# A change to a kernel

A Trainium2 kernel in raw Bass. Each change is traced through the code before it is run; then its result is given, and at the end why.

## The inputs

From the reference program:

~~~python
D_MODEL = 1024
BATCH = 1
SEQ = 1024
DEPTH = 1
D_MIX = D_MODEL
N_BRANCH = 3
LRU_HEADS = 4
LRU_BLOCK = D_MIX // LRU_HEADS
LRU_CONV_WIDTH = 4
LRU_C = 8.0
HGRN_HEADS = 8
HGRN_DK = D_MIX // HGRN_HEADS
HGRN_DV = D_MIX // HGRN_HEADS
HGRN_CHUNK = 64
GATE_CLIP = 30.0
CONF_WIDTH = 31
MEM_LEN = 256
XA_HEADS = 4
XA_HEAD_DIM = D_MODEL // XA_HEADS
D_FF = 4 * D_MODEL
EPS = 1e-6
IN_SPLIT_SIZES = (D_MIX, D_MIX,
                  D_MIX, D_MIX, D_MIX, D_MIX,
                  D_MIX, D_MIX,
                  N_BRANCH * D_MODEL)
N_IN = sum(IN_SPLIT_SIZES)
kernel_name = "hybrid_rglru_hgrn2_conformer_block"
~~~

The reference program's inputs, by name, type and shape:

~~~text
x: float32 [1, 1024, 1024]
mem: float32 [1, 256, 1024]
hgrn_lower_bounds: float32 [1, 1024]
norm_pre_mix: float32 [1, 1024]
norm_post_mix: float32 [1, 1024]
w_in: float32 [1, 1024, 11264]
lru_conv_w: float32 [1, 4, 1024]
lru_conv_b: float32 [1, 1024]
lru_wx: float32 [1, 4, 256, 256]
lru_bx: float32 [1, 1024]
lru_wa: float32 [1, 4, 256, 256]
lru_ba: float32 [1, 1024]
lru_lambda: float32 [1, 1024]
hgrn_norm_g: float32 [1, 128]
conf_dw_w: float32 [1, 31, 1024]
conf_dw_b: float32 [1, 1024]
conf_ln_g: float32 [1, 1024]
conf_ln_b: float32 [1, 1024]
w_branch: float32 [1, 3, 1024, 1024]
w_mix_out: float32 [1, 1024, 1024]
norm_pre_xa: float32 [1, 1024]
norm_post_xa: float32 [1, 1024]
mem_norm_g: float32 [1, 1024]
xa_wq: float32 [1, 1024, 1024]
xa_wkv: float32 [1, 1024, 2048]
xa_wo: float32 [1, 1024, 1024]
norm_pre_mlp: float32 [1, 1024]
norm_post_mlp: float32 [1, 1024]
mlp_w1: float32 [1, 1024, 4096]
mlp_w2: float32 [1, 4096, 1024]
~~~

## The kernel

This version passes the check below. Parts that the changes do not touch are left out, as marked.

~~~python
from contextlib import ExitStack
import concourse.bass as bass
from concourse import mybir
F32 = mybir.dt.float32
F32R = mybir.dt.float32r
U8 = mybir.dt.uint8
ACT = mybir.ActivationFunctionType
ALU = mybir.AluOpType
AX_X = mybir.AxisListType.X
P = 128
D = 1024
T = 1024
M = 256
KB = D // P
# ... lines 15 to 26 left out
XA_SCALE = float(D // XA_HEADS) ** -0.5
# ... lines 28 to 40 left out
N_GATE = N_HG + 4 * KB
N_BR = N_GATE + 3 * KB
N_MIX = N_BR + 2 * 3 * KB
# ... lines 44 to 47 left out
W_BR = N_BR
# ... lines 49 to 53 left out
BR_ORDER = ((0, 0), (1, 0), (0, 1), (1, 1), (2, 0), (2, 1))
# ... lines 55 to 60 left out
    def at(self, ins):
        ins.then_inc(self.sem, 1)
        self.k += 1
        return self.base + self.k
# ... lines 65 to 67 left out
        self.per, self.start, self.before = per, start, self.base + self.k
    def body(self, i):
        self.base, self.k = self.before + (i - self.start) * self.per, 0
    def end(self, n):
        assert self.k == self.per, (self.k, self.per)
        self.base, self.k = self.before + (n - self.start) * self.per, 0
def runs(eng, n, peel=1):
    yield from range(peel)
    with eng.Fori(peel, n) as i:
        yield i
def first(i):
    return type(i) is int and i == 0
def build(nc, xT, memT, wall, lru_gates, params, masks, ident_in, out):
    with ExitStack() as ctx:
        def sem(name):
            return ctx.enter_context(nc.semaphore(name))
        def sems(name, n=2):
            return [sem(f"{name}{i}") for i in range(n)]
        origin = -(-nc.sbuf_base // 64) * 64
        def at(name, offset, shape, dt=F32):
            return nc.alloc_sbuf_tensor_at(name, shape, dt, offset=origin + offset)
        ROW = T * 4
        HROW = HALF * 4
        ident = at("ident", 0, [P, P])
        ones = at("ones", 512, [P, P])
        par = at("par", 1472, [P, KB, NP])
        der = at("der", 1472 + 4 * KB * NP, [P, 16, KB])
        small = at("small", 1472 + 4 * KB * NP + 512, [P, 16])
        WGT = 1472 + 4 * KB * NP + 512 + 64
        w_raw = at("w_raw", WGT, [P, 2, KB, P])
        w_hi = at("w_hi", WGT + 2 * ROW, [P, 2, KB, P], F32R)
        w_lo = at("w_lo", WGT + 4 * ROW, [P, 2, KB, P], F32R)
        w_kv = at("w_kv", WGT + 2 * ROW, [P, 4, KB, P])
        KV_SLOT = (0, 2, 1, 3)
        M0 = N_CONF // 2
        HT = WGT + 6 * ROW
        h_hi = at("h_hi", HT, [P, KB, T], F32R)
        h_lo = at("h_lo", HT + KB * ROW, [P, KB, T], F32R)
        xsq = at("xsq", HT + 14 * ROW, [P, 2, T])
        CONV = HT + 16 * ROW
        PAD = CW - 1
        UB = (T + PAD + 2) * 4
        ub = [at(f"ub{p}", CONV + p * UB, [P, T + PAD]) for p in range(2)]
        sigb = at("sigb", CONV + 2 * UB, [P, T])
        cout = at("cout", CONV + 2 * UB + 3 * ROW, [P, T])
        gbuf = at("gbuf", CONV + 2 * UB + 4 * ROW, [P, T])
        lvmask = at("lvmask", CONV + 2 * UB + 3 * ROW, [P, LEVELS, HALF], U8)
        cmu = at("cmu", CONV + 2 * UB + 5 * ROW, [P, T])
        crs = at("crs", CONV + 2 * UB + 6 * ROW, [P, T])
        ARENA = CONV + 2 * UB + 7 * ROW
        kv_sb = [at(f"kv{i}", CONV + 2 * i * ROW, s, F32R) for i, s in
                 enumerate(([P, KB, M], [P, KB, M], [P, MT, D], [P, MT, D]))]
        macc = [at(f"macc{h}", CONV + h * 4 * ROW, [P, KB, HALF]) for h in range(2)]
        gst = [at(f"gst{i}", ARENA + (18 + i) * ROW, [P, 2, HALF]) for i in range(2)]
        cdev = at("cdev", HT + 8 * ROW, [P, KB, T])
        assert 5 * ROW <= 2 * UB + 3 * ROW
        xx = [at(f"xx{h}", CONV + h * 4 * ROW, [P, KB, HALF]) for h in range(2)]
        sqm = at("sqm", ARENA - ROW, [P, 2, HALF])
        x_sb = at("x_sb", ARENA, [P, KB, T])
        mem = at("mem", ARENA + 8 * ROW, [P, KB, M])
        mem_g = at("mem_g", ARENA + 10 * ROW, [P, KB, M])
        k_t = at("k_t", ARENA + 12 * ROW, [P, 2, M])
        m_rt = at("m_rt", ARENA + 12 * ROW + 2 * M * 4, [P, MT])
        m_id = at("m_id", ARENA + 13 * ROW, [P, MT, P])
        mem_sq = at("mem_sq", ARENA + 14 * ROW, [P, KB, M])
        x_acc = at("x_acc", ARENA + 16 * ROW, [P, T])
        x_r = at("x_r", ARENA + 17 * ROW, [P, T])
        m_acc = at("m_acc", ARENA + 18 * ROW, [P, M])
        m_r = at("m_r", ARENA + 18 * ROW + 1024, [P, M])
        ht = at("ht", ARENA + 14 * ROW, [P, 2, T])
        LXB = (T + 2 * LW) * 4
        lxb = [at(f"lxb{p}", ARENA + p * LXB, [P, T + LW - 1]) for p in range(2)]
        L = ARENA + 2 * LXB
        lxc = at("lxc", L, [P, 2, T])
        lxc_hi = at("lxc_hi", L + 2 * ROW, [P, 2, T], F32R)
        lxc_lo = at("lxc_lo", L + 4 * ROW, [P, 2, T], F32R)
        ltanh = at("ltanh", L + 2 * ROW, [P, 2, T])
        ldec = at("ldec", L + 4 * ROW, [P, 2, T])
        lg_raw = at("lg_raw", L + 6 * ROW, [P, 2, 2, 2 * P])
        lg_hi = at("lg_hi", L + 7 * ROW, [P, 2, 2, 2 * P], F32R)
        lg_lo = at("lg_lo", L + 8 * ROW, [P, 2, 2, 2 * P], F32R)
        lgx = at("lgx", L + 9 * ROW, [P, 2, T])
        lga = at("lga", L + 11 * ROW, [P, 2, T])
        lsq = at("lsq", L + 13 * ROW, [P, 2, T])
        lgel = at("lgel", L + 15 * ROW, [P, 2, T])
        TOP = L + 17 * ROW
        assert origin + TOP <= nc.sbuf_usable_end, (origin + TOP, nc.sbuf_usable_end)
        names = ("zc", "sp", "sn", "f", "b", "k", "q", "qp2", "kp", "kp2", "vt", "vtok", "gg", "attn",
                 "kr", "krt", "qpf", "state", "osq")
        hg = {}
        for i, name in enumerate(names):
            hg[name] = at(f"hg_{name}", ARENA + i * ROW, [P, T])
        hqp = [at(f"hg_qp{i}", ARENA + (7, 19)[i // 2] * ROW + i % 2 * HROW, [P, HALF]) for i in range(4)]
        hkp = [at(f"hg_kp{i}", ARENA + (8 + i // 2) * ROW + i % 2 * HROW, [P, HALF]) for i in range(3)]
        hg["qs"] = at("hg_qs", CONV, [P, T])
        hg["nw"] = at("hg_nw", CONV + 2 * UB + 6 * ROW, [P, T])
        assert ROW <= UB
        hg["oc"] = at("hg_oc", CONV + 2 * UB + ROW, [P, T])
        hg["rt"] = at("hg_rt", CONV + 2 * UB + 2 * ROW, [P, T])
        yb_hi = [at(f"yb_hi{s}", ARENA + s * 8 * ROW, [P, KB, HALF], F32R) for s in range(2)]
        yb_lo = [at(f"yb_lo{s}", ARENA + s * 8 * ROW + 4 * ROW, [P, KB, HALF], F32R) for s in range(2)]
        yst = [at(f"yst{i}", ARENA + (16 + i) * ROW, [P, 2, HALF]) for i in range(2)]
        nt = [at(f"nt{i}", ARENA + (17 - i) * ROW, [P, 2, HALF]) for i in range(2)]
        xs_mix = at("xs_mix", ARENA + 8 * ROW, [P, 4, 2, HALF])
        xs_xa = at("xs_xa", HT + 12 * ROW, [P, 4, 2, HALF])
        xs_end = at("xs_end", HT, [P, 4, 2, HALF])
        xs_of = (xs_mix, xs_mix, xs_xa, xs_xa, xs_xa, xs_end)
# ... lines 175 to 177 left out
        hx_hi = [at(f"hx_hi{h}", HT + h * 8 * ROW, [P, KB, HALF], F32R) for h in range(2)]
        hx_lo = [at(f"hx_lo{h}", HT + h * 8 * ROW + 4 * ROW, [P, KB, HALF], F32R) for h in range(2)]
        kh, kl = (at(f"k_{s}", HT + 2 * i * ROW, [P, KB, M], F32R) for i, s in enumerate(("hi", "lo")))
        vh, vl = (at(f"v_{s}", HT + (4 + 2 * i) * ROW, [P, MT, D], F32R) for i, s in enumerate(("hi", "lo")))
# ... lines 182 to 185 left out
        xa = ctx.enter_context(nc.psum_tensor("xa", [P, T], F32))
        xb = ctx.enter_context(nc.psum_tensor("xb", [P, T], F32))
        cacc = [xa, xb]
# ... lines 189 to 195 left out
        stat = [xa[:, h * HALF:(h + 1) * HALF] for h in range(2)]
# ... lines 197 to 202 left out
        conv_d = dram("conv_d", [KB, P, T])
# ... lines 204 to 206 left out
        x_d = dram("x_d", [D, T])
        branch_d = (lru_d, hgrn_d, conv_d)
        def half_pair(d, t, h):
            return d[bass.ds(t, 2), :, h * HALF:(h + 1) * HALF].rearrange("t p n -> p t n")
# ... lines 211 to 224 left out
        mm_done = sem("mm_done")
        evac = sems("evac")
        dve_step, act_step = sem("dve_step"), sem("act_step")
# ... lines 228 to 234 left out
        conv_done, conv_stored, glu_stored, glu_loaded = sem("conv_done"), sem("conv_stored"), sem("glu_stored"), sems("glu_loaded")
# ... lines 236 to 245 left out
        gate_stored = sems("gate_stored")
        csum_ready, cmean_mm, cmean_ready, cdev_ready, cdev_sq, cvar_ready, cvar_mm, cstd_ready = (
            sem(s) for s in ("csum_ready", "cmean_mm", "cmean_ready", "cdev_ready", "cdev_sq",
                             "cvar_ready", "cvar_mm", "cstd_ready"))
        cdev_loaded, y_loaded = sems("cdev_loaded", KB // 2), sems("y_loaded")
# ... lines 251 to 271 left out
        def _(pe):
# ... lines 273 to 295 left out
            def half_pair(m, r, hi, lo, between=None):
                for u in range(2):
                    if u and between:
                        between()
                    pe.wait_ge(w_split, 2 * (m - M0) + u + 1)
                    pe.wait_ge(evac[u], max(m - 1, N_BR // 2) if type(m) is int else m - 1)
                    product(u, half_bank(u, r), hi, lo).then_inc(mm_done, 1)
            def half_tiles(m0, hi, lo):
                with pe.Fori(m0 // 2, m0 // 2 + 2) as i:
                    for r in range(2):
                        half_pair(2 * i + r, r, hi, lo)
# ... lines 307 to 330 left out
            nc.tensor.matmul(xa[:, 0:M], ones[:], m_acc[:], start=True, stop=True).then_inc(mem_stat, 1)
# ... lines 332 to 354 left out
            with pe.Fori(0, KB // 2) as b:
# ... lines 356 to 362 left out
                for p in range(2):
                    for g, acc in enumerate((xa, xb)):
# ... lines 365 to 392 left out
            def keys_turn(h):
                pe.wait_ge(kr_ready, h)
                pe.wait_ge(vtok_done, h)
                in_order(NCH - 1, lambda slot, ch: nc.tensor.transpose(xa[:, slot], hg["kr"][:, ch], ident[:])).then_inc(ktr_done, 1)
            def chunk_states(h):
                pe.wait_ge(krt_done, h)
                in_order(NCH - 1, lambda slot, ch: nc.tensor.matmul(
                    xa[:, slot], hg["krt"][:, slot], hg["vtok"][:, ch], start=True, stop=True)).then_inc(ds_done, 1)
# ... lines 401 to 410 left out
            def head_stat(h):
                pe.wait_ge(osq_done, h)
                for n in range(2):
                    cols = slice(n * HALF, (n + 1) * HALF)
                    mm = nc.tensor.matmul(xa[:, cols], ones[:], hg["osq"][:, cols], start=True, stop=True)
# ... lines 416 to 427 left out
                half_of(1, 0)
                head_output(h)
                half_of(1, 1).then_inc(mm_done, 1)
                head_stat(h)
            for h in runs(pe, KB):
                m = N_HG // 2 + 2 * h
                if first(h):
                    full_tile(m, 0)
                    full_tile(m, 1)
                else:
                    tiles_beside_tail(m, h)
                take(m + 1, 0)
                half_of(0, 0)
                if first(h):
                    half_of(0, 1).then_inc(mm_done, 1)
                pe.wait_ge(evac[1], m + 1)
                if not first(h):
                    pe.wait_ge(oc_done, h)
                per_chunk(NCH, lambda c, ch: nc.tensor.matmul(
                    xb[:, ch], hg["k"][:, ch], hg["q"][:, ch], start=True, stop=True)).then_inc(diag_done, 1)
                if first(h):
                    take(m + 1, 1)
                    quarter_of(1, 0, 0)
                    level(h, 1)
                else:
                    half_of(0, 1).then_inc(mm_done, 1)
                    level(h, 1)
                    take(m + 1, 1)
                    quarter_of(1, 0, 0)
                level(h, 2)
                quarter_of(1, 0, 1)
                level(h, 3)
                quarter_of(1, 1, 0)
                level(h, 4)
                quarter_of(1, 1, 1).then_inc(mm_done, 1)
                level(h, 5)
                pe.wait_ge(evac[0], m + 2)
                if not first(h):
                    pe.wait_ge(hy_ready, h)
                per_chunk(NCH, lambda c, ch: nc.tensor.transpose(xa[:, ch], hg["vt"][:, ch], ident[:])).then_inc(vtr_done, 1)
            tiles_beside_tail(N_GATE // 2, KB)
            with pe.Fori(N_GATE // 2 + 1, N_BR // 2) as m:
                full_tile(m, 0)
                full_tile(m, 1)
            def all_tokens_sum(acc, ready, count, done):
                pe.wait_ge(ready, count)
                for n in range(2):
                    cols = slice(n * HALF, (n + 1) * HALF)
                    mm = nc.tensor.matmul(xa[:, cols], ones[:], acc[:, cols], start=True, stop=True)
# ... lines 477 to 490 stand in the diff
                pe.wait_ge(nacc_ready[h], q)
                if c < 4:
                    nc.tensor.matmul(stat[h], ones[:], nacc[h][:], start=True, stop=True).then_inc(nstat_done[h], 1)
                    return
                nc.tensor.matmul(stat[h], ones[:], nacc[h][:], start=True, stop=False)
                pe.wait_ge(ysq_done, KB * (h + 1))
                nc.tensor.matmul(stat[h], ones[:], sqm[:, 1], start=False, stop=True).then_inc(nstat_done[h], 1)
            def pre_stat(c):
                h, q = c % 2, 2 * (c // 2) + 2
                pe.wait_ge(nacc_ready[h], q)
                nc.tensor.matmul(stat[h], ones[:], nacc[h][:], start=True, stop=True).then_inc(nstat_done[h], 1)
            def half_stage(n0, hi, lo, c=None):
                m = n0 // 2
                half_pair(m, 0, hi, lo, (lambda: post_stat(c)) if c is not None else None)
                for j in range(1, 4):
                    half_pair(m + j, j % 2, hi, lo)
                if c is not None and c < 3:
                    pre_stat(c)
            pe.wait_ge(mg_split, 8)
            half_stage(N_MIX, hx_hi[0], hx_lo[0])
            pe.wait_ge(mg_split, 16)
            half_stage(N_MIX + KB, hx_hi[1], hx_lo[1], 0)
            pe.wait_ge(hx_split, 4)
            half_stage(N_Q, hx_hi[0], hx_lo[0], 1)
            pe.wait_ge(hx_split, 8)
            def scores(i):
                h, hd = divmod(i, XA_HEADS)
                for st in range(ST):
                    c = i * ST + st
                    if c >= ST:
                        pe.wait_ge(exp_done, c - ST + 1)
                    rows = slice(st * P, (st + 1) * P)
                    for k in range(2):
                        t = 2 * hd + k
                        mm = mm3(score_bank(st), yb_hi[h][:, t, rows], yb_lo[h][:, t, rows], kh[:, t], kl[:, t], k == 0, k == 1)
                    mm.then_inc(sc_done, 1)
            def probs_turn(i):
                pe.wait_ge(p_ready, ST * (i + 1))
                for mt in range(MT):
                    for st in range(ST):
                        at0 = mt * HALF + st * P
                        mm = nc.tensor.transpose(xa[:, at0:at0 + P], prob[i % 2][:, st, mt * P:(mt + 1) * P], ident[:])
                mm.then_inc(tr_done, 1)
            def values(i):
                pe.wait_ge(pt_split, i + 1)
                if i == 0:
                    pe.wait_ge(v_loaded, 32)
                    for u in range(2):
                        pe.wait_ge(evac[u], N_WO // 2)
# ... lines 540 to 555 left out
            for j in range(3):
                half_pair((N_Q + KB) // 2 + j, j % 2, hx_hi[1], hx_lo[1])
            half_pair(N_WO // 2 - 1, 1, hx_hi[1], hx_lo[1], first_scores)
# ... lines 559 to 566 left out
            half_pair(N_WO // 2, 0, yb_hi[0], yb_lo[0], last_but_one)
            values(7)
            pe.wait_ge(o_split, 14)
            for j in range(1, 4):
                half_pair(N_WO // 2 + j, j % 2, yb_hi[0], yb_lo[0])
            pe.wait_ge(o_split, 16)
            half_stage(N_WO + KB, yb_hi[1], yb_lo[1], 2)
            for h in range(2):
                n0 = N_MLP + h * 2 * FFB * KB
                pe.wait_ge(hx_split, 8 + 4 * (h + 1))
                for kind, b in MLP_ORDER:
                    if kind == "up" and b == 0:
                        half_stage(n0, yb_hi[h], yb_lo[h], 3 + h)
                    elif kind == "up":
                        half_tiles(n0 // 2, yb_hi[h], yb_lo[h])
# ... lines 582 to 589 left out
        def _(dve):
            v = nc.vector
            s = Steps(dve, dve_step)
            def done(ins):
                s.wait(s.at(ins))
# ... lines 595 to 598 left out
            def newton(y, t, total, scale):
                done(v.scalar_tensor_tensor(t, total, EPS / scale, t, ALU.add, ALU.mult))
                return v.scalar_tensor_tensor(y, t, 1.5, y, ALU.subtract, ALU.mult)
# ... lines 602 to 626 left out
            done(newton(m_r[:], m_acc[:], xa[:, 0:M], 1.0 / D))
# ... lines 628 to 685 left out
            done(newton(x_r[:], x_acc[:], xb[:], 1.0 / D))
# ... lines 687 to 701 left out
            def conv_taps(src, c, taps, base):
                for j in taps:
                    w = pc(c, CONF_W + j)
                    acc = cacc[j % 2][:]
                    if j == CW - 1:
                        s.wait(base + j - 1)
                        ins = v.scalar_tensor_tensor(cout[:], src[:, j:j + T], w, acc, ALU.mult, ALU.add)
# ... lines 709 to 717 left out
            def cout_free(q, stored):
                if stored:
                    dve.wait_ge(conv_stored, 16 * q)
            def conv_end(q, stored, last, even=cout, odd=cacc[1]):
                s.wait(last)
                add(cout[:], even[:], odd[:]).then_inc(conv_done, 1)
# ... lines 724 to 726 left out
                add(cmu[:], cmu[:], cout[:]).then_inc(csum_ready, 1)
# ... lines 728 to 826 left out
            def states(h):
                dve.wait_ge(ylru_stored, 16 * KB // 2)
                dve.wait_ge(ds_done, h)
                done(v.tensor_copy(hg["state"][:, 0:CHUNK], xa[:, 0:CHUNK]))
                for c in range(1, NCH - 1):
                    ch = slice(c * CHUNK, (c + 1) * CHUNK)
                    end = TIME_ORDER[c] * CHUNK + (CHUNK - 1 if c < NCH // 2 else 0)
                    ins = v.scalar_tensor_tensor(hg["state"][:, ch], hg["state"][:, (c - 1) * CHUNK:c * CHUNK],
                                                 f[:, end:end + 1], xa[:, ch], ALU.mult, ALU.add)
# ... lines 836 to 842 left out
            def normed_output(h, gated):
                dve.wait_ge(hrt_done, h)
                done(newton(hg["rt"][:], hg["nw"][:], xa[:], 1.0 / P))
# ... lines 846 to 902 left out
            with dve.Fori(1, KB) as h:
                s.body(h)
                head(h)
            s.end(KB)
            scores_out(KB - 1, LEVELS)
            states(KB)
            normed_output(KB, gated_output(KB, N_GATE // 2))
            dve.wait_ge(glu_loaded[0], 16)
            cout_free(KB // 2 - 1, True)
            last = conv_taps(ub[1], KB - 2, range(CW), s.base + s.k)
            conv_end(KB // 2 - 1, True, last)
            def centred(p):
                idx, j = divmod(p, 4)
                h = BR_ORDER[idx][1]
                cols = slice(h * HALF, (h + 1) * HALF)
                dve.wait_ge(cdev_ready, KB)
                dve.wait_ge(y_split, p - 1)
                for u in range(2):
                    mul(yst[p % 2][:, u], cdev[:, 2 * j + u, cols], crs[:, cols]).then_inc(y_pre, 1)
            def split_branch(p):
                idx, j = divmod(p, 4)
                dve.wait_ge(y_hi_done, p + 1)
                low(yb_lo[idx % 2][:, 2 * j:2 * j + 2], yst[p % 2][:], yb_hi[idx % 2][:, 2 * j:2 * j + 2]).then_inc(y_split, 1)
            v.memset(ub[0][:, 0:PAD], 0.0)
            done(v.memset(crs[:], 0.0))
            for i in range(KB // 2):
                dve.wait_ge(glu_loaded[1 - i % 2], 16 * ((i + 1) // 2) + 16)
                cout_free(i + KB // 2, True)
                base = s.base + s.k
                if i < KB // 2 - 1:
                    last = conv_taps(ub[i % 2], 2 * i + 1, range(CW), base)
                else:
                    conv_taps(ub[i % 2], 2 * i + 1, range(9), base)
                    split_branch(i - 1)
                    conv_taps(ub[i % 2], 2 * i + 1, range(9, 25), base)
                    split_branch(i)
                    last = conv_taps(ub[i % 2], 2 * i + 1, range(25, CW), base)
                conv_end(i + KB // 2, True, last)
                if 0 < i < KB // 2 - 1:
                    split_branch(i - 1)
            def mixed_low(q):
                h, j = BR_ORDER[q // 4][1], q % 4
                for u in range(2):
                    t = 2 * j + u
                    dve.wait_ge(mg_hi_done, KB * h + t + 1)
                    low(hx_lo[h][:, t], macc[h][:, t], hx_hi[h][:, t]).then_inc(mg_split, 1)
            def deviations(j):
                dve.wait_ge(cdev_loaded[j], 16)
                for u in range(2):
                    t = 2 * j + u
                    sub(cdev[:, t], cmu[:], cdev[:, t]).then_inc(cdev_ready, 1)
            def variance(j):
                for u, buf in enumerate((cout, gbuf)):
                    dve.wait_ge(cdev_sq, 2 * j + u + 1)
                    if j or u:
                        dve.wait_ge(cvar_ready, 2 * j + u)
                    add(crs[:], crs[:], buf[:]).then_inc(cvar_ready, 1)
            for q in range(24):
                idx, j = divmod(q, 4)
                br, h = BR_ORDER[idx]
                m = N_BR // 2 + q
                slot = gst[q % 2]
                if q < 20:
                    if BR_ORDER[idx + 1][0] == 2:
                        centred(q + 4)
                    split_branch(q + 4)
                dve.wait_ge(g_loaded[q % 2], 16 * (q // 2) + 16)
                for u in range(2):
                    dve.wait_ge(mm_done, 2 * m + u + 1)
                    out_ = slot[:, u] if br else macc[h][:, 2 * j + u]
                    mul(out_, half_bank(u, q % 2), slot[:, u]).then_inc(evac[u], 1)
                if br:
                    if br == 2:
                        dve.wait_ge(g_used, sums_to(4 * BR_ORDER.index((1, h)) + j))
                    for u in range(2):
# ... lines 978 to 992 stand in the diff
            def post_sums(c, j):
                h = c % 2
                for u in range(2):
                    t = 2 * j + u
                    if t == 0:
                        continue
                    dve.wait_ge(sq_done, KB * c + t + 1)
                    if t > 1:
                        dve.wait_ge(sum_used, 6 * c + t - 1)
                    if t < KB - 1:
                        add(sums[h], sums[h], sqm[:, u]).then_inc(sum_used, 1)
                    else:
                        add(nacc[h][:], sums[h], sqm[:, u]).then_inc(nacc_ready[h], 1)
            def root(c, q):
                h = c % 2
                dve.wait_ge(nrt_done[h], q)
                done(newton(rn[h][:], nacc[h][:], stat[h], 1.0 / D))
            def residual(c, j):
                h = c % 2
                pair = xx[h][:, 2 * j:2 * j + 2]
                if c < 4:
                    if j == 0:
                        for u in range(2):
                            dve.wait_ge(evac[u], (N_MIX, N_MIX + KB, N_WO, N_WO + KB)[c] // 2 + 4)
                    both = rn[h][:].rearrange("p (o n) -> p o n", o=1).to_broadcast([P, 2, HALF])
                    last = s.at(mul(pair, pair, both))
                else:
                    for u in range(2):
                        t = 2 * j + u
                        last = s.at(scaled(xx[h][:, t], xx[h][:, t], par[:, t, G_POST_MLP:G_POST_MLP + 1], rn[h][:]))
                s.wait(last)
                dve.wait_ge(xs_loaded[j], 16 * (c + 1))
                sub(pair, xs_of[c][:, j], pair).then_inc(x_new, 1)
            def pre_low(c, j):
                h, gain = c % 2, (G_PRE_XA, G_PRE_MLP)[c // 2]
                hi, lo = ((hx_hi, hx_lo), (yb_hi, yb_lo))[c // 2]
                for u in range(2):
                    t = 2 * j + u
                    dve.wait_ge(hn_hi_done, KB * c + t + 1)
                    ins = v.scalar_tensor_tensor(lo[h][:, t], xx[h][:, t], par[:, t, gain:gain + 1], hi[h][:, t].bitcast(F32),
                                                 ALU.mult, ALU.subtract)
                ins.then_inc(hx_split, 1)
            def pre_sums(c, j):
                h = c % 2
                sq = nt[j % 2]
                dve.wait_ge(xnsq_done, 4 * c + j + 1)
                if j == 0:
                    ins = add(sums[h], sq[:, 0], sq[:, 1])
                else:
                    dve.wait_ge(xn_used, 3 * c + j)
                    done(add(sums[h], sums[h], sq[:, 0]))
# ... lines 1044 to 1069 left out
            def query_out(h, t):
                dve.wait_ge(q_hi_done, KB * h + t + 1)
                low(yb_lo[h][:, t], half_bank(t % 2, t // 2 % 2), yb_hi[h][:, t]).then_inc(evac[t % 2], 1)
# ... lines 1073 to 1110 left out
            def value_low(i, dt):
                h, hd = divmod(i, XA_HEADS)
                dve.wait_ge(o_hi_done, 2 * i + dt + 1)
                low(yb_lo[h][:, 2 * hd + dt], value_bank(i, dt), yb_hi[h][:, 2 * hd + dt]).then_inc(o_split, 1)
# ... lines 1115 to 1117 left out
            for i in range(2 * XA_HEADS):
                more = i + 2 < 2 * XA_HEADS
                dve.wait_ge(pt_hi_done, i + 1)
                low(pt_lo[:], xa[:].rearrange("p (m n) -> p m n", m=MT), pt_hi[:]).then_inc(pt_split, 1)
# ... lines 1122 to 1207 left out
        def _(act):
            a = nc.scalar
            s = Steps(act, act_step)
            def done(ins):
                s.wait(s.at(ins))
            def copy(out, x, scale=1.0):
                return a.activation(out, x, ACT.Copy, scale=scale)
            def rsqrt(y, t, x, scale):
                done(a.activation(y, x, ACT.Abs_reciprocal_sqrt, bias=eps, scale=scale))
                return a.activation(t, y, ACT.Square, scale=(scale / 2) ** 0.5)
# ... lines 1218 to 1221 left out
            rsqrt(m_r[:], m_acc[:], xa[:, 0:M], 1.0 / D).then_inc(mem_rt, 1)
# ... lines 1223 to 1239 left out
            rsqrt(x_r[:], x_acc[:], xb[:], 1.0 / D).then_inc(x_rt, 1)
# ... lines 1241 to 1260 left out
            for b in runs(act, KB // 2):
# ... lines 1262 to 1274 left out
                for p in range(2):
                    for g, (out_, acc, bias) in enumerate(((lgx, xa, LRU_BX), (lga, xb, LRU_BA))):
# ... lines 1277 to 1288 left out
            def state_keys(h):
                act.wait_ge(ktr_done, h)
                last = (NCH - 1) * CHUNK
                copy(hg["krt"][:, 0:last], xa[:, 0:last]).then_inc(krt_done, 1)
# ... lines 1293 to 1301 left out
            def output_norm(h):
                act.wait_ge(hstat_done, h)
                rsqrt(hg["rt"][:], hg["nw"][:], xa[:], 1.0 / P).then_inc(hrt_done, 1)
            def head(h):
# ... lines 1306 to 1320 left out
                ins.then_inc(evac[0], 1)
                act.wait_ge(lv_ready, LEVELS * h + 1)
                act.wait_ge(mm_done, 2 * m + 4)
                a.activation(hg["sp"][:], ps[1][:], ACT.Sigmoid).then_inc(hsigg, 1)
                act.wait_ge(vtr_done, h + 1)
                copy(hg["vtok"][:], xa[:]).then_inc(vtok_done, 1)
            act.wait_ge(glu_stored, 16 * (KB // 2 + 1))
            head(0)
            s.loop(1, start=1)
            with act.Fori(1, KB) as h:
                s.body(h)
                head(h)
            s.end(KB)
            state_keys(KB)
            def branch_high(p):
                idx, j = divmod(p, 4)
                y = yst[p % 2]
                if BR_ORDER[idx][0] == 2:
                    for u in range(2):
                        act.wait_ge(y_pre, KB * BR_ORDER[idx][1] + 2 * j + u + 1)
                        c = 2 * j + u
                        last = s.at(a.activation(y[:, u], y[:, u], ACT.Silu, bias=pc(c, CONF_LB), scale=pc(c, CONF_G)))
                    s.wait(last)
                else:
                    act.wait_ge(y_loaded[p % 2], 16 * (p // 2 + 1))
                copy(yb_hi[idx % 2][:, 2 * j:2 * j + 2], y[:]).then_inc(y_hi_done, 1)
            for i in range(4):
                for r in range(3):
                    for u, buf in enumerate((sigb, gbuf)):
                        m = N_GATE // 2 + 3 * i + r
                        if r or not first(i):
                            act.wait_ge(gate_stored[u], 48 * i + 16 * r)
                        act.wait_ge(mm_done, 2 * m + u + 1)
                        a.activation(buf[:], ps[u][:], ACT.Sigmoid).then_inc(evac[u], 1)
                        if first(i) and r == 0:
                            (output, output_norm)[u](KB)
                    if r == 1:
                        branch_high(i)
            def mixed_high(q):
                h, j = BR_ORDER[q // 4][1], q % 4
                for u in range(2):
                    t = 2 * j + u
                    act.wait_ge(g_used, sums_to(q - 1) + u + 1)
                    copy(hx_hi[h][:, t], macc[h][:, t]).then_inc(mg_hi_done, 1)
            for q in range(24):
                idx, j = divmod(q, 4)
                if idx and j == 0:
                    act.wait_ge(mm_done, N_BR + KB * idx)
                if q < 20:
                    branch_high(q + 4)
# ... lines 1371 to 1379 stand in the diff
                        else:
                            act.wait_ge(cvar_ready, t - 1)
# ... lines 1382 to 1388 stand in the diff
            def post_evict(c, j):
                h, gain = c % 2, (G_POST_MIX, G_POST_XA)[c // 2]
                m = (N_MIX, N_MIX + KB, N_WO, N_WO + KB)[c] // 2 + j
                if j == 0 and c < 2:
                    act.wait_ge(mg_split, KB * (c + 1))
                elif j == 0:
                    act.wait_ge(hx_split, 4 * (c - 1))
                    act.wait_ge(nacc_ready[h], 2)
                    act.wait_ge(x_stored, 16 * 8)
                for u in range(2):
                    t = 2 * j + u
                    act.wait_ge(mm_done, 2 * m + u + 1)
                    if t > 2:
                        act.wait_ge(sum_used, 6 * c + t - 2)
                    elif t and c:
                        act.wait_ge(nacc_ready[1 - h], 2 * ((c - 1) // 2) + 1)
                    a.activation(sqm[:, u] if t else sums[h], half_bank(u, j % 2), ACT.Square).then_inc(sq_done, 1)
                    a.activation(xx[h][:, t], half_bank(u, j % 2), ACT.Identity, scale=par[:, t, gain:gain + 1]).then_inc(evac[u], 1)
            def norm_root(c, q):
                h = c % 2
                act.wait_ge(nstat_done[h], q)
                rsqrt(rn[h][:], nacc[h][:], stat[h], 1.0 / D).then_inc(nrt_done[h], 1)
            def load_residual(c, j):
                act.dma_start(xs_of[c][:, j], rows_pair(xT if c < 2 else x_d, j, c % 2)).then_inc(xs_loaded[j], 16)
            def new_x(c, j):
                h = c % 2
                act.wait_ge(x_new, 4 * c + j + 1)
                pair = xx[h][:, 2 * j:2 * j + 2]
                if c >= 4:
                    act.dma_start(rows_pair(out, j, h), pair).then_inc(out_stored, 16)
                    return
                act.dma_start(rows_pair(x_d, j, h), pair).then_inc(x_stored, 16)
                if c % 2 == 0:
                    load_residual(c + 1, j)
                gain, hi = (G_PRE_XA, G_PRE_MLP)[c // 2], (hx_hi, yb_hi)[c // 2][h]
                for u in range(2):
                    t = 2 * j + u
                    a.activation(hi[:, t], xx[h][:, t], ACT.Identity, scale=par[:, t, gain:gain + 1]).then_inc(hn_hi_done, 1)
                if j > 1:
                    act.wait_ge(xn_used, 3 * c + j - 1)
                elif c:
                    act.wait_ge(nacc_ready[1 - h], 2 * ((c - 1) // 2) + 2)
                a.activation(nt[j % 2][:], pair, ACT.Square).then_inc(xnsq_done, 1)
            def chain(c, pair):
                q = 2 * (c // 2) + 1
                norm_root(c, q)
                pair(0)
                new_x(c, 0)
                new_x(c, 1)
                if c % 2:
                    pair(1)
                new_x(c, 2)
# ... lines 1441 to 1457 left out
            def query_high(h, t):
                act.wait_ge(mm_done, N_Q + KB * h + t + 1)
                copy(yb_hi[h][:, t], half_bank(t % 2, t // 2 % 2)).then_inc(q_hi_done, 1)
# ... lines 1461 to 1490 left out
            for i in range(2 * XA_HEADS):
# ... lines 1492 to 1495 left out
                copy(pt_hi[:], xa[:].rearrange("p (m n) -> p m n", m=MT)).then_inc(pt_hi_done, 1)
                if i + 2 < 2 * XA_HEADS:
                    exponentials(i + 2)
                for dt in range(2):
                    act.wait_ge(pv_done, 2 * i + dt + 1)
                    copy(yb_hi[h][:, 2 * hd + dt], value_bank(i, dt)).then_inc(o_hi_done, 1)
# ... lines 1502 to 1561 left out
        def _(sp):
            def weights(m, u, shift=0):
                if type(m) is not int or m > M0:
                    sp.wait_ge(w_split, 2 * (m - M0) + u - 1)
                sp.dma_start(w_raw[:, u], wall[bass.ds(2 * m + u - shift, 1)].rearrange("o p n -> p (o n)")).then_inc(w_loaded[u], 16)
            def weight_tiles(n0, n1, shift=0):
                with sp.Fori(n0 // 2, n1 // 2) as m:
                    for u in range(2):
                        weights(m, u, shift)
            def weights_of(m, q):
                weights(m + q // 2, q % 2)
# ... lines 1573 to 1591 left out
            def conf_store(i):
# ... lines 1593 to 1595 left out
                sp.dma_start(one(conv_d, 2 * i - 2), cout[:]).then_inc(conv_stored, 16)
# ... lines 1597 to 1633 left out
            for h in runs(sp, KB):
                m = N_HG // 2 + 2 * h
                for q in range(4):
                    weights_of(m, q)
                if first(h):
                    lru_store(KB // 2)
                    sp.wait_ge(conv_stored, 16 * (KB // 2 - 1))
                    sp.dma_start(lvmask[:].rearrange("p l n -> p (l n)").bitcast(F32), masks).then_inc(mask_in, 16)
                    sp.wait_ge(glu_stored, 16 * (KB // 2 + 1))
                    sp.dma_start(ub[1][:, PAD:], one(glu_d, KB // 2)).then_inc(glu_loaded[0], 16)
                else:
                    hgrn_store(h)
                    sp.sem_inc(hy_free, 1)
            def gate_store(m):
                for u, buf in enumerate((sigb, gbuf)):
                    sp.wait_ge(evac[u], m)
                    sp.dma_start(one(gate_d, 2 * m - 2 + u - N_GATE), buf[:]).then_inc(gate_stored[u], 16)
            def load_branch(p):
                idx, j = divmod(p, 4)
                if p >= 2:
                    sp.wait_ge(y_split, p - 1)
                sp.dma_start(yst[p % 2][:], half_pair(branch_d[BR_ORDER[idx][0]], 2 * j, BR_ORDER[idx][1])).then_inc(y_loaded[p % 2], 16)
            def odd_conv_store(i):
                sp.wait_ge(conv_done, KB // 2 + i)
                sp.dma_start(one(conv_d, 2 * i - 1), cout[:]).then_inc(conv_stored, 16)
            def load_glu(i):
                sp.dma_start(ub[i % 2][:, PAD:], one(glu_d, i)).then_inc(glu_loaded[1 - i % 2], 16)
            sp.wait_ge(evac[1], N_GATE // 2 - 1)
            load_glu(0)
            for g in range(12):
                m = N_GATE // 2 + g
                for u in range(2):
                    weights(m, u)
                if g:
                    gate_store(m)
                if g == 2:
                    hgrn_store(KB)
                    load_branch(0)
                    load_branch(1)
                if g == 4:
                    sp.wait_ge(conv_done, KB // 2)
                    sp.dma_start(one(conv_d, KB - 2), cout[:]).then_inc(conv_stored, 16)
                    load_glu(1)
                if g in (6, 8, 10):
                    i = g // 2 - 2
                    odd_conv_store(i)
                    if i > 1:
                        load_branch(i)
                    if i < 3:
                        load_glu(i + 1)
            for q in range(24):
                idx, j = divmod(q, 4)
# ... lines 1686 to 1693 stand in the diff
                elif q > 1:
                    if BR_ORDER[(q - 2) // 4][0]:
                        sp.wait_ge(g_used, sums_to(q - 2))
                    else:
# ... lines 1698 to 1709 stand in the diff
                    load_branch(q + 5)
            shift = 24
            for n in (N_MIX, N_MIX + KB, N_Q):
                shift += KB if n == N_MIX + KB else 0
                weight_tiles(n, n + KB, shift)
            shift += KB
            kv_in = ((kh, k_loaded), (kl, k_loaded), (vh, v_loaded), (vl, v_loaded))
            for t in range(KB):
                weights((N_Q + KB) // 2 + t // 2, t % 2, shift)
                if t == KB // 2:
                    sp.wait_ge(mm_done, N_Q + KB)
                if t >= KB // 2:
                    q = t - KB // 2
                    buf, loaded = kv_in[q]
                    sp.dma_start(buf[:].bitcast(F32).rearrange("p a b -> p (a b)"), kv_d[q]).then_inc(loaded, 16)
            weight_tiles(N_WO, N_WO + KB, shift)
            weight_tiles(N_WO + KB, N_MLP, shift + KB)
            shift += KB
            weight_tiles(N_MLP, N_MLP + 2 * FFB * KB, shift)
            weight_tiles(N_MLP + 2 * FFB * KB, N_END, shift + 2 * FFB * KB)
            sp.wait_ge(out_stored, 16 * 8)
def kernel(x, mem, hgrn_lower_bounds, norm_pre_mix, norm_post_mix, w_in, lru_conv_w, lru_conv_b, lru_wx, lru_bx,
           lru_wa, lru_ba, lru_lambda, hgrn_norm_g, conf_dw_w, conf_dw_b, conf_ln_g, conf_ln_b, w_branch, w_mix_out,
           norm_pre_xa, norm_post_xa, mem_norm_g, xa_wq, xa_wkv, xa_wo, norm_pre_mlp, norm_post_mlp, mlp_w1, mlp_w2):
    import numpy as np
    import concourse.bacc as bacc
    from concourse.bass_utils import run_bass_kernel_spmd
    f32 = np.float32
    def tiles(w):
        w = np.asarray(w, f32)
        return w.reshape(KB, P, -1, P).transpose(2, 1, 0, 3).reshape(-1, P, KB * P)
    win = tiles(np.asarray(w_in)[0]).reshape(-1, KB, P, KB * P)
    lx, ly, hq, hf, hi, hgate, ca, cg = (win[i] for i in range(8))
    wk, wv = np.asarray(xa_wkv)[0][:, :D], np.asarray(xa_wkv)[0][:, D:]
    wv = np.asarray(wv, f32).reshape(KB // 2, 2, P, 2, HALF).transpose(3, 0, 2, 1, 4).reshape(KB, P, KB * P)
    wall = [tiles(wk), wv]
    for c in range(KB):
        wall += [cg[c:c + 1], ca[c:c + 1]]
    for b in range(KB // 2):
        wall += [lx[2 * b:2 * b + 2], ly[2 * b:2 * b + 2]]
    for h in range(KB):
        wall += [w[h:h + 1] for w in (hf, hq, hi, hgate)]
    wall += [win[8 + i] for i in range(3)]
    wall += [tiles(np.asarray(w_branch)[0, i]) for i in range(3)]
    wall += [tiles(np.asarray(w)[0]) for w in (w_mix_out, xa_wq, xa_wo)]
    w1, w2 = np.asarray(mlp_w1)[0], np.asarray(mlp_w2)[0]
    for kind, b in MLP_ORDER:
        block = slice(b * D, (b + 1) * D)
        wall.append(tiles(w1[:, block] if kind == "up" else w2[block]))
# ... lines 1759 to 1781 left out
    out = nc.dram_tensor("out", [D, T], F32, kind="ExternalOutput").ap()
# ... lines 1783 to 1785 left out
~~~

## The check

Each version is built for the chip and then run in the instruction-level simulator with its race detector on. The run must end, and the outputs must be finite and agree with the reference within bounds. A version can fail by a data race, a semaphore race, a deadlock, NaN or inf, wrong values, a read of memory that it has not written, or a refusal by the build. The simulator fills memory that was never written with NaN and refuses most reads of bytes that still belong to an earlier tile.

## Change 1, to the kernel above

~~~diff
--- before.py
+++ after.py
@@ -477,14 +477,14 @@
                 mm.then_inc(done, 1)
             for i in range(6):
                 pe.wait_ge(y_split, 4 * (i + 1))
-                if i > 1:
+                if i not in (0, 2):
                     half_tiles((N_BR + KB * i) // 2, yb_hi[i % 2], yb_lo[i % 2])
                     continue
                 for j in range(4):
-                    half_pair(N_BR // 2 + 4 * i + j, j % 2, yb_hi[i], yb_lo[i])
+                    half_pair(N_BR // 2 + 4 * i + j, j % 2, yb_hi[i % 2], yb_lo[i % 2])
                     if i == 0 and j == 0:
                         all_tokens_sum(cmu, csum_ready, KB, cmean_mm)
-                    if i == 1 and j == 2:
+                    if i == 2 and j == 1:
                         all_tokens_sum(crs, cvar_ready, KB, cvar_mm)
             def post_stat(c):
                 h, q = c % 2, 2 * (c // 2) + 1
@@ -978,15 +978,15 @@
                         dve.wait_ge(evac[u], m + 1)
                         t = 2 * j + u
                         add(macc[h][:, t], macc[h][:, t], slot[:, u]).then_inc(g_used, 1)
-                if 0 < q < 5:
+                if q in (1, 3, 5, 7):
                     if q == 1:
                         dve.wait_ge(cmean_ready, 1)
-                    deviations(q - 1)
-                if 1 < q < 6:
-                    variance(q - 2)
+                    deviations(q // 2)
+                if q in (2, 4, 6, 8):
+                    variance(q // 2 - 1)
                 if q and BR_ORDER[(q - 1) // 4][0] == 2:
                     mixed_low(q - 1)
-                if q == 7:
+                if q == 10:
                     dve.wait_ge(cstd_ready, 1)
                     done(newton(crs[:], cout[:], xa[:], 1.0 / D))
             mixed_low(23)
@@ -1371,9 +1371,9 @@
                 if q == 0:
                     act.wait_ge(cmean_mm, 1)
                     copy(cmu[:], xa[:], 1.0 / D).then_inc(cmean_ready, 1)
-                if 0 < q < 5:
+                if q in (1, 3, 5, 7):
                     for u, buf in enumerate((cout, gbuf)):
-                        t = 2 * q - 2 + u
+                        t = q - 1 + u
                         act.wait_ge(cdev_ready, t + 1)
                         if q == 1:
                             act.wait_ge((conv_stored, gate_stored[1])[u], (16 * KB, 16 * 3 * KB // 2)[u])
@@ -1382,7 +1382,7 @@
                         a.activation(buf[:], cdev[:, t], ACT.Square).then_inc(cdev_sq, 1)
                 if q and BR_ORDER[(q - 1) // 4][0] == 2:
                     mixed_high(q - 1)
-                if q == 7:
+                if q == 10:
                     act.wait_ge(cvar_mm, 1)
                     rsqrt(crs[:], cout[:], xa[:], 1.0 / D).then_inc(cstd_ready, 1)
             mixed_high(23)
@@ -1686,8 +1686,10 @@
                 br, h = BR_ORDER[idx]
                 m = N_BR // 2 + q
                 for u in range(2):
-                    weights(m, u, KB * (idx - br))
+                    if q != 1 or u:
+                        weights(m, u, KB * (idx - br))
                 if q == 0:
+                    weights(m + 1, 0, KB * (idx - br))
                     gate_store(m)
                     for u in range(2):
                         sp.wait_ge(gate_stored[u], 16 * 3 * KB // 2)
@@ -1698,12 +1700,12 @@
                         for u in range(2):
                             sp.wait_ge(evac[u], m - 1)
                 sp.dma_start(gst[q % 2][:], half_pair(gate_d, KB * br + 2 * j, h)).then_inc(g_loaded[q % 2], 16)
+                if q in (1, 3, 5, 7):
+                    sp.wait_ge(conv_stored, 16 * (KB - (q == 1)))
+                    t = q - 1
+                    sp.dma_start(cdev[:, t:t + 2], conv_d[t:t + 2].rearrange("t p n -> p t n")).then_inc(cdev_loaded[q // 2], 16)
                 if q == 1:
                     odd_conv_store(KB // 2)
-                    sp.wait_ge(conv_stored, 16 * KB)
-                if 0 < q < 5:
-                    t = 2 * q - 2
-                    sp.dma_start(cdev[:, t:t + 2], conv_d[t:t + 2].rearrange("t p n -> p t n")).then_inc(cdev_loaded[q - 1], 16)
                 if q == 0:
                     load_branch(4)
                 if q + 5 < 16:
~~~

### Trace

1. The diff, hunk by hunk.
   - PE branch loop: i=1 becomes `half_tiles`, and i=2 is unrolled with `yb_hi[i % 2]`. The `crs` sum into `xa` moves from i=1, j=2 (q=6) to i=2, j=1 (q=9). It touches `cvar_ready`, `cvar_mm` and `mm_done`.
   - DVE: `deviations` at q=1,3,5,7 and `variance` at q=2,4,6,8. The final `newton(crs, cout, xa)` moves from q=7 to q=10.
   - ACT: squares into `cout`/`gbuf` at q=1,3,5,7 with `t = q - 1 + u`.
   - ACT: `rsqrt(crs, cout, xa)` moves from q=7 to q=10.
   - SP: the load of weight (q=1, u=0) moves into q=0, ahead of `gate_store(m)`.
   - SP: the `cdev` loads go to q=1,3,5,7, the first one before `odd_conv_store(KB // 2)` with a wait of 16*7.

2. PE counts. For i=2 the pairs are m = N_BR//2+8..11 with r = 0,1,0,1, the same banks as `half_tiles` would give. `half_pair` with an integer m waits for max(m-1, N_BR//2), which is m-1 here. For i=1, `half_tiles` starts at an even m0, and its register wait is also m-1. The buffers are `yb_hi[0]` for i=2 and `yb_hi[1]` for i=1. Order and increments are preserved.

3. SP weights. Does the early `weights(m + 1, 0)` lock? It waits `w_split >= 2*(m-M0)+1`, meaning the split of (m,0), whose load was issued just before. The splitter's own lines are left out. The gate store that follows is for g=11, and ACT's evacuation of g=11 needs `gate_stored` at 48*3+32 = 176, which is 11 stores, all issued by g=11. So PE can finish g=11 without the store now delayed. The sequence (m,0),(m,1),(m+1,0),(m+1,1) is kept, and q=1 loads only u=1. No cycle is seen in the printed lines.

4. SP `cdev`. Is the wait of 112 enough? Issued before it are conv stores 1 to 3 even, KB-2 even, and odd i=1,2,3: seven DMAs, 7*16 = 112. The eighth, `odd_conv_store(4)`, is issued only afterwards, so 112 means all seven landed in full and no other increment can fill the count. That is the form the Trainium skill's DMA page requires, where only the full increments say that the data landed. conv_d[0] and conv_d[1] are among them. From q=3 the wait is 128. `cdev` covers HT+8 to HT+16 ROW, over `h_lo`; its last reader is PE's gate product, and `gate_store(m)` waited `evac[u] >= N_BR//2`. This closes.

5. Deviations and squares. q=1: `deviations(0)` waits `cdev_loaded[0]`; ACT takes t=0,1. q=2: `variance(0)` waits cdev_sq 1,2. q=3: ACT t=2 waits cdev_ready 3 and cvar_ready 1. q=7: t=6,7. q=8: `variance(3)` takes cvar_ready to 8. `variance(j)` comes one turn after ACT's squares, and ACT's waits for it are on an earlier turn. No cycle.

6. Variance sum. PE at q=9 first issues the q=9 pair, then waits `cvar_ready >= 8`, given by DVE in its q=8 turn. The q=9 pair needs only evac of q=8. ACT q=10 waits `cvar_mm`; DVE q=10 waits `cstd_ready`. `xa` was last read by ACT's copy to `cmu`, before `cmean_ready` and so before any deviation. `centred` first reads `crs` at q=12 (p=16), after q=10. No deadlock and no stale `crs`.

7. Is `cout`, the temporary of `rsqrt` and `newton`, still free at q=10? In bytes: ROW=4096 and UB=(1024+30+2)*4=4224, so 2*UB = 2*ROW+256. `cout` is at CONV+2UB+3ROW = CONV+5ROW+256, up to CONV+6ROW+256. `macc[1]` is at CONV+4ROW, KB tiles of 2048 bytes, up to CONV+8ROW. Tiles 2 and 3 fill CONV+5ROW to CONV+6ROW, and tile 4 begins at CONV+6ROW. They share bytes with `cout`.

8. Who writes `macc[1]`, and when? `BR_ORDER[2] = (0, 1)`, so for q=8..11 br is 0 and h is 1, and `out_ = ... macc[h][:, 2 * j + u]`. q=8 writes tiles 0,1 (CONV+4ROW to 5ROW, clear of `cout`). q=9 writes tiles 2,3, over `cout` from its start. q=10 writes tiles 4,5, over the last 256 bytes of `cout` and over `gbuf`. In the old order the last use of `cout` was q=7, ahead of all this. `variance(3)` at q=8 is still ahead of the q=9 write on DVE. The q=10 `rsqrt` is not.

9. Does anything order ACT's write of `cout` against DVE's q=9 multiply? ACT waits `cvar_mm >= 1`. PE issues that sum after the q=9 products, having waited only for `cvar_ready` 8 and evac of q=8; DVE's q=9 multiply merely waits `mm_done` for q=9. ACT's other wait in that turn is in `branch_high(14)`: `y_loaded[0]`, from SP's `load_branch(14)`, which waits `y_split >= 13`. DVE gives 13 splits up to p=12, in its q=8 turn. The SP wait for q=9 on `g_used` concerns `sums_to(7)`. None of these passes DVE's q=9 evacuation, so the two writes are unordered.

10. The q=10 multiply into tile 4 gives a second pair. DVE waits `mm_done` for q=10, whose products PE issues after the sum; ACT's Square into `cout` waits only for the sum. DVE's wait on `cstd_ready` comes later in its turn, after the multiply. The first 256 bytes of tile 4 are therefore written by two engines with no order, whatever holds for q=9.

11. Values too. `newton` writes `t` = `cout` on DVE after its own q=9 multiply, so tiles 2,3 of `macc[1]` hold deviation factors when q=13 adds branch 1. That is certain on every schedule, though finite. `crs` at CONV+8ROW+256 lies outside `macc[1]`, and `cmu` is last read at q=7, before tiles 6,7 are written at q=11.

12. Weighing. The SP, PE and square schedules close by steps 2 to 6. The delayed root uses `cout` after `macc[1]` has begun to occupy it. The run should meet the unordered ACT write of `cout` against DVE's writes of `macc[1]` first, during q=9 and q=10, and the race detector reports it before the wrong output could be compared. The forecast is a data race, with wrong values behind it.

Verdict before the run: it fails with a data race (chance of passing: 3 in 100).

### Result

The version failed with a data race.

~~~text
RaceCondition: Single-core race (core 0)
WRITE(cout_64) without proper synchronization with prior op WRITE(macc1_74) which is DVE instruction #1033, but this WRITE is only synchronized with DVE instructions through #1031.
Prior Instruction I-8266 : DVE TensorTensor wait:S[mm_done]>=123 out=[dt.float32@macc1_74_set+1024:[[4096, 128], [1, 512]]] in=[dt.float32@ps0_set+512:[[1024, 128], [1, 512]], dt.float32@gst1_76_set:[[1024, 128], [1, 512]]] op=AluOpType.mult  update:S[evac0]++1
Current Instruction I-10708 : ACT Activation wait:S[act_step]>=20 out=[dt.float32@cout_64_set:[[1024, 128], [1, 1024]]] in=[dt.float32@crs_68_set:[[1024, 128], [1, 1024]], 0, 0.02209708691207961, 0] func=ActivationFunctionType.Square  update:S[cstd_ready]++1
~~~

## Trying a fix

Steps 7 to 9 found it: the message's ACT Square into `cout_64` is the q=10 `rsqrt`, and DVE #1033, at `macc1_74_set+1024`, is q=9's write of tile 2. The root needs scratch still free at q=10; `cmu` lies there, and keeps the later root.

~~~diff
--- before.py
+++ after.py
@@ -989,5 +989,5 @@
                 if q == 10:
                     dve.wait_ge(cstd_ready, 1)
-                    done(newton(crs[:], cout[:], xa[:], 1.0 / D))
+                    done(newton(crs[:], cmu[:], xa[:], 1.0 / D))
             mixed_low(23)
             def post_sums(c, j):
@@ -1385,5 +1385,5 @@
                 if q == 10:
                     act.wait_ge(cvar_mm, 1)
-                    rsqrt(crs[:], cout[:], xa[:], 1.0 / D).then_inc(cstd_ready, 1)
+                    rsqrt(crs[:], cmu[:], xa[:], 1.0 / D).then_inc(cstd_ready, 1)
             mixed_high(23)
             def post_evict(c, j):
~~~

`cmu` spans CONV+7*ROW+256 to CONV+8*ROW+256, so only tiles 6 and 7 of `macc[1]` share its bytes, and DVE writes them at q=11, after the q=10 `done(newton(...))`. Its last readers, `deviations(3)`, finish before ACT passes `cdev_ready` 8 at q=7. Variance's `cout` and `gbuf` reads are ordered through `cvar_ready` and the sum. No count changes. The remaining risk is a left-out user of those bytes or a later hidden fault. Chance of passing: 90 in 100.

The patched version passed the check.

The pass confirms that both uses of the root's temporary in `cmu` are ordered and give right values in the simulator; the patched version was not run on a chip. The patch cures the fault by moving both writes off the bytes of tiles 2 to 4 of `macc[1]`, to bytes that `macc[1]` takes only at q=11. It adds no wait, count or tile, and the root stays at q=10. It gives up only the mean, dead after q=7. Left-out lines could hold another user of the bytes of `cmu`; that none is in the way rests on the pass.

## Why change 1 failed

The deciding rule comes from the code: where two names lie on the same bytes, each write of one by ACT or DVE must be ordered against every use of the other, by a wait or an explicit drain, or by a chain of waits across engines, and must not destroy a value that is still needed. Before the change, DVE waited for `cstd_ready` and ran its own `newton` at q=7, before any write of `macc[1]`. A chip would be harmed too: `newton` writes `cout` after the q=9 multiply, so `macc[1]` is overwritten whichever way the race falls (not run).

The trace in hindsight. One detail in steps 6 and 9 is false: the q=9 pair's wait for `evac[u]` at m-1 covers the evacuation of q=7, not of q=8. The order that does reach DVE's q=8 turn comes from `cvar_ready` 8, so the conclusion stands. Steps 7 to 9 decided it. The message settles step 9's missing order. Step 10's second pair and step 11's wrong values were not shown by the failing run; the patched version has neither, because the root's temporary is now `cmu`. Step 3 left the splitter's unseen lines open. The patched version keeps that weight order, and its pass shows no deadlock there in the simulator.

To carry over. When a computation is moved later in an unrolled schedule, compare the bytes of its scratch buffers with every alias that comes into use between the old and new places, find what orders each engine's accesses to the shared bytes, and check that no value still needed is overwritten.
